# Uniform row-wise loads and stores, and a finer split of the last tile with a two-part final store

A Trainium2 kernel in Tile, reviewed for correctness before it was run.

## The reference

~~~python
import numpy as np
def setup_inputs():
    batch, seq_len, vocab = 8, 1024, 8192
    logits = np.random.randn(batch, seq_len, vocab).astype(np.float32)
    labels = np.random.randint(0, vocab, (batch, seq_len)).astype(np.int32)
    return {
        "logits": logits,
        "labels": labels,
    }
def reference(logits: np.ndarray, labels: np.ndarray) -> np.ndarray:
    logits_max = np.max(logits, axis=-1, keepdims=True)
    exp_logits = np.exp(logits - logits_max)
    softmax = exp_logits / np.sum(exp_logits, axis=-1, keepdims=True)
    batch, seq_len, vocab = logits.shape
    one_hot = np.zeros_like(logits)
    batch_idx = np.arange(batch)[:, None]
    seq_idx = np.arange(seq_len)[None, :]
    one_hot[batch_idx, seq_idx, labels] = 1.0
    return (softmax - one_hot).astype(np.float32)
import numpy as _np_drawn
_drawn = setup_inputs
def setup_inputs():
    _np_drawn.random.seed(115843249)
    return _drawn()
~~~

## The kernel before

This version passed the check below.

~~~python
from contextlib import ExitStack
import concourse.bass as bass
import concourse.tile as tile
from concourse import mybir
from concourse._compat import with_exitstack
P = 128
G = 2
SLOTS = 3
LOADS = "sstrrwwwwwwwwwwwwwwwwwwwwwrrrrrr"
STORES = "rrrrrrrrrrrrrrrrrrrrrrrrrrrrrrrr"
@with_exitstack
def kernel_body(
    ctx: ExitStack,
    tc: tile.TileContext,
    logits: bass.AP,
    labels: bass.AP,
    out: bass.AP,
):
    nc = tc.nc
    fp32 = mybir.dt.float32
    i32 = mybir.dt.int32
    i16 = mybir.dt.int16
    Act = mybir.ActivationFunctionType
    Alu = mybir.AluOpType
    x_nv = logits.flatten_outer_dims()
    o_nv = out.flatten_outer_dims()
    N, V = x_nv.shape
    T = N // P
    B = T // G
    lab_bp = labels.rearrange("a b -> (a b)").rearrange("(b q) -> b q", q=G * P)
    x_b = x_nv.rearrange("(b p j) v -> b p j v", p=P, j=G)
    o_b = o_nv.rearrange("(b p j) v -> b p j v", p=P, j=G)
    const = ctx.enter_context(tc.tile_pool(name="const", bufs=1))
    psum = ctx.enter_context(tc.tile_pool(name="psum", bufs=1, space=bass.MemoryType.PSUM))
    X = const.tile([P, SLOTS, G, V], fp32)
    lab_raw = const.tile([B, G * P], labels.dtype)
    lab_f = const.tile([B, G, P], fp32)
    ident = const.tile([B, B], fp32)
    lab = const.tile([P, G, B], fp32)
    m, s, r = (const.tile([P, T], fp32, name=n) for n in ("m", "s", "r"))
    iota = psum.tile([P, V], i16)
    lab_ps = iota[:].bitcast(fp32)[:, :T].rearrange("p (j b) -> p j b", j=G)
    with tc.tile_critical():
        sem = tc.alloc_semaphore
        got = [[sem(f"got{i}{q}") for q in range(2)] for i in range(SLOTS)]
        put = [[sem(f"put{i}{q}") for q in range(2)] for i in range(SLOTS)]
        lab_got, dve, act, pe, pool = (sem(n) for n in ("lab_got", "dve", "act", "pe", "pool"))
        count = {}
        def run(engine, waits, counter, method, **operands):
            waits = list(dict.fromkeys(waits))
            for w in waits[:-1]:
                engine.wait_ge(*w)
            instruction = getattr(engine, method)(**operands)
            for w in waits[-1:]:
                instruction._wait_ge(*w)
            step = 16 if method == "dma_start" else 1
            instruction.then_inc(counter, step)
            count[counter.name] = count.get(counter.name, 0) + step
            return counter, count[counter.name]
        w_raw = run(nc.scalar, [], lab_got, "dma_start", out=lab_raw[:], in_=lab_bp)
        w = run(nc.gpsimd, [], pool, "memset", ap=ident[:], constant=0.0)
        w_ident = run(
            nc.gpsimd, [w], pool, "affine_select",
            out=ident[:], in_=ident[:], compare_op=Alu.not_equal, fill=1.0,
            base=0, pattern=[[-1, B]], channel_multiplier=1,
        )
        made = X[:, SLOTS - 1, G - 1, :].bitcast(i16)[:, :V]
        w_made = run(
            nc.gpsimd, [], pool, "iota", out=made, pattern=[[1, V]], base=0, channel_multiplier=0
        )
        step = mybir.dt.size(labels.dtype) // 4
        lab32 = lab_raw[:].bitcast(i32).rearrange("b (p j s) -> b j p s", j=G, s=step)
        w_lab = run(nc.vector, [w_raw], dve, "tensor_copy", out=lab_f[:], in_=lab32[:, :, :, 0])
        for j in range(G):
            w = run(
                nc.tensor, [w_ident, w_lab], pe, "transpose",
                out=lab_ps[:, j, :], in_=lab_f[:, j, :], identity=ident[:],
            )
        w_turned = run(nc.vector, [w], dve, "tensor_copy", out=lab[:], in_=lab_ps)
        w_iota = run(
            nc.vector, [w_turned, w_made], dve, "tensor_scalar",
            out=iota[:].bitcast(i32), in0=made.bitcast(i32), scalar1=0, scalar2=None, op0=Alu.bitwise_or,
        )
        every, rows = slice(0, P), slice(0, G)
        one = [slice(j, j + 1) for j in range(G)]
        halves = [slice(i, P, 2) for i in range(2)]
        PIECES = {
            "r": [(every, js) for js in one],
            "s": [(ps, js) for js in one for ps in halves],
            "t": [(ps, one[0]) for ps in halves] + [(every, js) for js in one[1:]],
            "w": [(every, rows)],
        }
        def meets(a, b):
            sets = [[set(range(*d.indices(n))) for d, n in zip(p, (P, G))] for p in (a, b)]
            return all(x & y for x, y in zip(*sets))
        loaded, stored, finished = {}, {}, []
        last_made = [((every, slice(G - 1, G)), w_iota)]
        def load(b):
            loaded[b] = []
            before = stored.get(b - SLOTS, last_made if b == SLOTS - 1 else [])
            for piece in PIECES[LOADS[b]]:
                ps, js = piece
                free = [w for other, w in before if meets(piece, other)]
                queue = nc.scalar if ps == halves[1] else nc.sync
                w = run(
                    queue, free, got[b % SLOTS][js.start], "dma_start",
                    out=X[ps, b % SLOTS, js, :], in_=x_b[b, ps, js, :],
                )
                loaded[b].append((piece, w))
        def store(t):
            b, j = divmod(t, G)
            stored.setdefault(b, [])
            for q, piece in enumerate(PIECES[STORES[b]]):
                ps, js = piece
                if js.stop != j + 1:
                    continue
                w = run(
                    nc.scalar, [finished[t]], put[b % SLOTS][q], "dma_start",
                    out=o_b[b, ps, js, :], in_=X[ps, b % SLOTS, js, :],
                )
                stored[b].append((piece, w))
        def row(t):
            return X[:, t // G % SLOTS, t % G, :]
        def row_max(t):
            b, j = divmod(t, G)
            arrived = {w[0].name: w for piece, w in loaded[b] if meets(piece, (every, one[j]))}
            return run(
                nc.vector, arrived.values(), dve, "tensor_reduce",
                out=m[:, t : t + 1], in_=row(t), axis=mybir.AxisListType.X, op=Alu.max, negate=True,
            )
        for b in range(SLOTS):
            load(b)
        w_max = row_max(0)
        for t in range(T):
            x = row(t)
            label = lab[:, t % G, t // G : t // G + 1]
            w = run(
                nc.scalar, [w_max], act, "activation",
                out=x, in_=x, func=Act.Exp, bias=m[:, t : t + 1], scale=1.0, accum_out=s[:, t : t + 1],
            )
            w_sum = run(nc.vector, [w], dve, "reciprocal", out=r[:, t : t + 1], in_=s[:, t : t + 1])
            if t + 1 < T:
                if (t + 1) % G == 0 and (t + 1) // G >= SLOTS:
                    load((t + 1) // G)
                w_max = row_max(t + 1)
            if t > 0:
                store(t - 1)
            n = 1 if t + 1 < T else 2
            cols = [slice(i * V // n, (i + 1) * V // n) for i in range(n)]
            scaled = [
                run(
                    nc.scalar, [w_sum], act, "activation",
                    out=x[:, c], in_=x[:, c], func=Act.Copy, bias=0.0, scale=r[:, t : t + 1],
                )
                for c in cols
            ]
            for c, w in zip(cols, scaled):
                w = run(
                    nc.vector, [w], dve, "scalar_tensor_tensor",
                    out=x[:, c], in0=iota[:, c], scalar=label, in1=x[:, c],
                    op0=Alu.is_equal, op1=Alu.subtract, reverse1=True,
                )
            finished.append(w)
        store(T - 1)
        for b in range(B - SLOTS, B):
            for _, w in stored[b]:
                nc.scalar.wait_ge(*w)
_INS = ['logits', 'labels']
_OUTS = [((8, 1024, 8192), 'float32')]
def kernel(**inputs):
    import numpy as _np
    import concourse.bacc as _bacc
    import concourse.tile as _tile
    from concourse import mybir as _mybir
    from concourse.bass_utils import run_bass_kernel_spmd as _run
    nc = _bacc.Bacc("TRN2", target_bir_lowering=False, num_devices=1)
    arrays, args = {}, []
    for name in _INS:
        a = _np.ascontiguousarray(inputs[name])
        if a.dtype.kind in "iu":
            a = a.astype(_np.int64)
        arrays[f"in_{name}_dram"] = a
        args.append(nc.dram_tensor(f"in_{name}_dram", a.shape, _mybir.dt.from_np(a.dtype), kind="ExternalInput").ap())
    for i, (shape, dtype) in enumerate(_OUTS):
        dt = _mybir.dt.from_np(_np.dtype(dtype))
        args.append(nc.dram_tensor(f"out_{i}_dram", shape, dt, kind="ExternalOutput").ap())
    with _tile.TileContext(nc) as tc:
        kernel_body(tc, *args)
    r = _run(nc, [arrays], core_ids=[0])
    got = tuple(r.results[0][f"out_{i}_dram"] for i in range(len(_OUTS)))
    return got[0]
~~~

## The change

The kernel computes softmax minus one-hot over 64 tiles of 128 rows, keeping three two-tile blocks in SBUF. This version loads every block after the first three one row-tile at a time, so a load can start as soon as its own half of the slot is stored. It also drops the store table. To shorten the tail, the last tile is scaled and corrected in four column pieces, and its output leaves in two halves, the first while VectorE still works on the second.

~~~diff
--- before.py
+++ after.py
@@ -5,10 +5,10 @@
 from concourse._compat import with_exitstack
 P = 128
 G = 2
 SLOTS = 3
-LOADS = "sstrrwwwwwwwwwwwwwwwwwwwwwrrrrrr"
-STORES = "rrrrrrrrrrrrrrrrrrrrrrrrrrrrrrrr"
+LOADS = "sst" + "r" * 29
+LAST = 4
 @with_exitstack
 def kernel_body(
     ctx: ExitStack,
     tc: tile.TileContext,
@@ -106,20 +106,16 @@
                     queue, free, got[b % SLOTS][js.start], "dma_start",
                     out=X[ps, b % SLOTS, js, :], in_=x_b[b, ps, js, :],
                 )
                 loaded[b].append((piece, w))
-        def store(t):
+        def store(t, done, c=slice(0, V)):
             b, j = divmod(t, G)
-            stored.setdefault(b, [])
-            for q, piece in enumerate(PIECES[STORES[b]]):
-                ps, js = piece
-                if js.stop != j + 1:
-                    continue
-                w = run(
-                    nc.scalar, [finished[t]], put[b % SLOTS][q], "dma_start",
-                    out=o_b[b, ps, js, :], in_=X[ps, b % SLOTS, js, :],
-                )
-                stored[b].append((piece, w))
+            piece = (every, one[j])
+            w = run(
+                nc.scalar, [done], put[b % SLOTS][j], "dma_start",
+                out=o_b[b, :, j, c], in_=X[:, b % SLOTS, j, c],
+            )
+            stored.setdefault(b, []).append((piece, w))
         def row(t):
             return X[:, t // G % SLOTS, t % G, :]
         def row_max(t):
             b, j = divmod(t, G)
@@ -143,28 +139,33 @@
                 if (t + 1) % G == 0 and (t + 1) // G >= SLOTS:
                     load((t + 1) // G)
                 w_max = row_max(t + 1)
             if t > 0:
-                store(t - 1)
-            n = 1 if t + 1 < T else 2
+                store(t - 1, finished[t - 1])
+            n = 1 if t + 1 < T else LAST
             cols = [slice(i * V // n, (i + 1) * V // n) for i in range(n)]
             scaled = [
                 run(
                     nc.scalar, [w_sum], act, "activation",
                     out=x[:, c], in_=x[:, c], func=Act.Copy, bias=0.0, scale=r[:, t : t + 1],
                 )
                 for c in cols
             ]
-            for c, w in zip(cols, scaled):
-                w = run(
+            done = [
+                run(
                     nc.vector, [w], dve, "scalar_tensor_tensor",
                     out=x[:, c], in0=iota[:, c], scalar=label, in1=x[:, c],
                     op0=Alu.is_equal, op1=Alu.subtract, reverse1=True,
                 )
-            finished.append(w)
-        store(T - 1)
+                for c, w in zip(cols, scaled)
+            ]
+            finished.append(done[-1])
+        half = V // 2
+        store(T - 1, done[LAST // 2 - 1], slice(0, half))
+        store(T - 1, done[LAST - 1], slice(half, V))
         for b in range(B - SLOTS, B):
-            for _, w in stored[b]:
+            last = {w[0].name: w for _, w in stored[b]}
+            for w in last.values():
                 nc.scalar.wait_ge(*w)
 _INS = ['logits', 'labels']
 _OUTS = [((8, 1024, 8192), 'float32')]
 def kernel(**inputs):
~~~

## The check

The check is the build for the chip, then a run in the instruction-level simulator with its race detector on. The run must end, and the outputs must be finite and agree with the reference within bounds. The ways it can end:

A. it passes
B. a data race: two accesses to the same memory (SBUF, PSUM or DRAM) that nothing orders, a PSUM bank conflict among them
C. a semaphore race: a wait that different increments can meet, or an increment or clear that is not ordered with a wait and can change what the wait sees
D. deadlock or hang: instructions wait on each other for ever, whether the build finds the cycle, the simulator stops, or the run times out
E. NaN or inf turns up in an output or on the way
F. wrong values: finite, but they differ from the reference by more than the check allows
G. a read of memory that was never written or still holds another tile's data, or an access out of bounds
H. the build refuses the kernel: no space, an operand or instruction that the hardware rules do not allow, or a check of the builder such as low-precision accumulation
I. the chip stops the program with an error

## The review, before the run

**Final store (new, most at risk).** Tile 63 is block 31, slot 1, `j = 1`.
- Both halves increment `put[1][1]`. Blocks 1, 4, …, 28 give ten stores, so the count is 160 beforehand, then 176 and 192.
- Two DMAs in flight on one semaphore are unsafe for any wait below the full sum. The Trainium skill's DMA page says an intermediate value does not tell which bytes landed.
- The only wait after these increments is built by `last = {w[0].name: w for _, w in stored[b]}`, which keeps the later entry, 192. That value needs all 32 new increments, so 176 is never waited on.
- The earlier wait at 160 belongs to `load(31)` on sync. Both final stores depend on that load through `got[1][1]`, the max, the exp, the scale and the DVE pass. They cannot supply its increments.
- The version that passed already had this shape: the "s" loads put two DMAs on `got[0][0]` and wait only for 32.

**Which DVE results each half needs.** `LAST = 4` gives columns 0–2048, 2048–4096, 4096–6144 and 6144–8192.
- `done[LAST // 2 - 1]` is `done[1]`. VectorE runs in order on one counter, so that value covers pieces 0 and 1, exactly `slice(0, half)`. `done[3]` covers the rest.
- While the first half is read by DMA, VectorE writes only columns from 4096 up, which are disjoint bytes.
- The four ScalarE scales each wait `w_sum`, which follows the exp of the whole row. Each DVE piece waits its own scale.

**Loads.** `"sst" + "r" * 29` has 32 entries, matching B.
- For b ≥ 3, piece j waits only for stored pieces it `meets`, that is `put[slot][j]` of block b−3. That store waited for the last DVE write of the row.
- `load((t + 1) // G)` is called at odd t ≥ 5. At t = 5 it needs `stored[0]`, whose two entries were appended at t = 1 and t = 2. Later trips keep that distance, so no wait is missing.
- `row_max` picks `got[slot][j]` through `meets`. Slot 0 counts go 32, 48, …, 192; in slot 2, `j = 1` starts at 16. All values come from `count`.
- Block 2 as "t" still waits for `w_iota` on `j = 1`, the region holding the staged iota.

**Deadlock.** At trip t, ACT runs exp(t), store(t−1), scale(t). DVE runs reciprocal(t), max(t+1), correction(t). Max(t+1) needs the load that follows store(t−5), issued on ACT at trip t−4. Sync holds only loads, in order. At the end, ACT has issued all four scales before it waits on `done[1]`, so DVE can proceed. No cycle.

**Drain.** Blocks 29, 30 and 31 cover slots 2, 0 and 1 with both `j`, so all six `put` semaphores are waited at their final values.

**Shapes and DRAM.** `o_b[b, :, j, c]` and `X[:, b % SLOTS, j, c]` are both [128, width]. The integer index replaces a length-one slice. The two output halves write disjoint columns. The interleaving of `j = 0` and `j = 1` rows in DRAM existed before.

**PSUM and operands.** `iota[:, c]` slices are 2048 int16 values, 4096 bytes, starting on bank boundaries. They are only read by VectorE here, and ScalarE and TensorE do not touch PSUM by then. The iota was fully written at setup, so there is no uninitialised read.

**Space and numerics.** Allocations are unchanged; X takes 192 KiB per partition and the small tiles about 4 KiB, under the roughly 208 KiB usable. Splitting an elementwise pass changes no value. Max subtraction and the exp sum are untouched.

**Leftovers.** `LAST`, `half`, `every` and `one` are defined before use, and the default `c=slice(0, V)` sees V. No reference to `STORES` remains.

The least trusted place is the pair of final stores sharing `put[1][1]`. It closes because the drain waits only for 192.

A 93%, B 2%, C 2%, D 1%, E 0.3%, F 0.5%, G 0.4%, H 0.6%, I 0.2%.

Forecast: A.

## The result

The version passed the check. It also gave the right result on a Trainium2 chip.

## An earlier try

An earlier version of this change failed with a semaphore race:

~~~text
SemaphoreRace: Activation (I-552) waits for semaphore $109 put11 >= 176, which can be met by Activation (I-544) (incremented it to 176) and also by Activation (I-545) (incremented it to 192): on hardware the wait may pass after either.
~~~

From that version to this one:

~~~diff
--- before.py
+++ after.py
@@ -163,7 +163,8 @@
         store(T - 1, done[LAST // 2 - 1], slice(0, half))
         store(T - 1, done[LAST - 1], slice(half, V))
         for b in range(B - SLOTS, B):
-            for _, w in stored[b]:
+            last = {w[0].name: w for _, w in stored[b]}
+            for w in last.values():
                 nc.scalar.wait_ge(*w)
 _INS = ['logits', 'labels']
 _OUTS = [((8, 1024, 8192), 'float32')]
~~~

## Why

**The drain after the two final stores.** This is the place the runs decide.
- `put[1][1]` is named `put11`. It serves `j = 1` of blocks 1, 4, …, 28, which is ten stores and 160. Block 31 then adds two stores, `store(T - 1, done[LAST // 2 - 1], slice(0, half))` and `store(T - 1, done[LAST - 1], slice(half, V))`, reaching 176 and 192.
- In the earlier try the drain ran `for _, w in stored[b]:`, so ScalarE waited for 176 and then for 192. Neither final store waits for the other's data, so either one's increments can be part of 176. The tool says this: "waits for semaphore $109 put11 >= 176, which can be met by Activation (I-544) (incremented it to 176) and also by Activation (I-545) (incremented it to 192)".
- The values 176 and 192 identify these as the two final stores.
- The repair is `last = {w[0].name: w for _, w in stored[b]}`. Entries are appended in the order in which `run` counts them, so the kept value is the highest, 192. It needs every increment of both stores. That is the only difference between the two versions, so the drain's separate wait for 176, on a semaphore that both stores increment, is what the detector refused.
- By the code, the earlier try also waited for 192 right after 176, so nothing left the kernel on the strength of 176. Whether its output would have been right was not run.
- `row_max` already used this idiom: `arrived = {w[0].name: w for piece, w in loaded[b] if meets(piece, (every, one[j]))}` waits only for 32 where two half-partition loads share one semaphore.

**The other waits on the `put` semaphores.** `load(b)` waits for the stores of block b−3. Each such semaphore has had one store per block up to then. Its next store depends on the load that waited, through the max, exp, scale and correction. At most one store per semaphore is in flight until the end, so those waits have one meaning.

**What each half reads.** The four correction pieces are 2048 columns wide. VectorE is in order on counter `dve`, so `done[1]` covers columns 0–4095 and `done[3]` the rest. While the first half leaves, VectorE writes only columns from 4096 up. Waiting for `done[0]` would have left columns 2048–4095 unordered against the DMA, a data race (not run). `LAST = 3` would fail likewise: `done[0]` ends at column 2730 while `half` is 4096 (not run).

**Refilling a slot one row at a time.** `free = [w for other, w in before if meets(piece, other)]` lets row j of block b wait only for row j of block b−3. The pieces name disjoint bytes of `X`, so nothing of the other row is touched. Letting row 1's load wait only for row 0's store, with row 0's load left as it is, would let that load overwrite data still being read (not run).

**Queue order.** ScalarE issues exp(t), store(t−1), scale(t). VectorE issues reciprocal(t), max(t+1), correction(t). Max(t+1) needs a load that waits for store(t−5), issued at trip t−4. The waits run backwards in code order, so no cycle forms.

**Not settled.** No run removes any other line, so the arguments for the halves, the refill and the queues rest on code and on the clean pass. Whether the change is faster is not shown.

## On a chip

The chip gave the right result, so little is left open about its values; other timings and the speed of the new tail are not shown. The earlier try is not shown on the chip, so what its wait for 176 would do there rests on the Trainium skill's DMA page: an intermediate count does not tell which DMA's bytes have landed.

## The review in hindsight

The forecast was right. The step that decided it is under "Final store": "The only wait after these increments is built by `last = {w[0].name: w for _, w in stored[b]}`, which keeps the later entry, 192."

The review reached the numbers of the earlier try's message, 176 and 192 on `put[1][1]`, by counting ten stores before the last tile. It also said why 176 would be unsafe, and named the pair of final stores as the least trusted place. The earlier try failed exactly there, with the one line that the review relied on missing.

Its check of the wait at 160 was needed too. It showed that neither final store can supply that wait's increments, because both depend on the load that waits.

No real flaw shows. The remaining items, such as the column ranges of `done[1]` and `done[3]` and the queue order, agree with the code and with the pass.

## What to carry to other kernels

When one transfer is split in two on the same semaphore, list every wait on that semaphore that can still be pending when the two are issued, earlier ones included, and every wait after them, including the drain at the end of the kernel. If neither DMA waits for the other and nothing else increments the semaphore meanwhile, only the full sum has one meaning; a wait at the first one's value can be met by increments of either, and the race detector refused it in the earlier try although a wait for the full sum followed. For such a pair wait only at its last count, and check that no later increment can reach the semaphore before that wait; or give each DMA in flight its own semaphore.
